# A change to a kernel

A Trainium2 kernel in Tile. Each change is traced through the code before it is run; then its result is given, and at the end why.

## The inputs

From the reference program:

~~~python
D_MODEL = 1024
BATCH = 1
SEQ = 1024
DEPTH = 2
CTX_LEN = 256
GRID_W = 64
ROPE_BASE = 10000.0
NORM_EPS = 1e-6
NEG_INF = -1e30
A_HEADS = 8
A_KV_HEADS = 2
A_HEAD_DIM = 64
A_WIDTH = A_HEADS * A_HEAD_DIM
A_KV_WIDTH = A_KV_HEADS * A_HEAD_DIM
WINDOW = 128
A_BLOCK = 128
B_GROUPS = 8
B_WIDTH = D_MODEL // 2
B_GROUP_DIM = B_WIDTH // B_GROUPS
CHUNK = 128
EVEN_MIX = A_WIDTH + B_WIDTH
EVEN_SPLITS = [A_WIDTH, A_WIDTH + A_KV_WIDTH, A_WIDTH + 2 * A_KV_WIDTH,
               A_WIDTH + 2 * A_KV_WIDTH + B_WIDTH, A_WIDTH + 2 * A_KV_WIDTH + 2 * B_WIDTH]
EVEN_IN = A_WIDTH + 2 * A_KV_WIDTH + 2 * B_WIDTH + EVEN_MIX
C_HEADS = 16
C_NOPE = 64
C_ROPE = 32
C_V = 64
Q_RANK = 256
KV_RANK = 128
C_WIDTH = C_HEADS * C_V
ODD_SPLITS = [Q_RANK, Q_RANK + KV_RANK, Q_RANK + KV_RANK + C_ROPE]
ODD_IN = Q_RANK + KV_RANK + C_ROPE + C_WIDTH
Q_BLOCK = 128
N_EVEN = (DEPTH + 1) // 2
N_ODD = DEPTH // 2
kernel_name = 'hybrid_dit_window_gmlp_mla'
_drawn_inputs = setup_inputs
def setup_inputs(seed: int = 0) -> dict:
    key = jax.random.key(seed)
    ks = jax.random.split(key, 24)
    f32 = jnp.float32
    def nrm(k, shape, s=1.0):
        return jax.random.normal(k, shape, f32) * s
    def w(k, shape, fan_in, g=1.0):
        return nrm(k, shape, g * fan_in ** -0.5)
    def gain(k, shape):
        return 1.0 + nrm(k, shape, 0.05)
    return {
        'x': nrm(ks[0], (BATCH, SEQ, D_MODEL)),
        'c': nrm(ks[1], (BATCH, D_MODEL)),
        'ctx': nrm(ks[2], (BATCH, CTX_LEN, D_MODEL)),
        'c_ctx': nrm(ks[3], (D_MODEL,)),
        'norm_g': gain(ks[4], (DEPTH, D_MODEL)),
        'w_ada': w(ks[5], (DEPTH, D_MODEL, 3 * D_MODEL), D_MODEL, 0.5),
        'b_ada': nrm(ks[6], (DEPTH, 3 * D_MODEL), 0.02),
        'w_in0': w(ks[7], (N_EVEN, D_MODEL, EVEN_IN), D_MODEL),
        'sink0': nrm(ks[8], (N_EVEN, A_HEADS), 0.5),
        'gm_ln_g': gain(ks[9], (N_EVEN, B_WIDTH)),
        'gm_ln_b': nrm(ks[10], (N_EVEN, B_WIDTH), 0.02),
        'gm_ws': w(ks[11], (N_EVEN, B_GROUPS, CHUNK, CHUNK), CHUNK),
        'gm_bs': 1.0 + nrm(ks[12], (N_EVEN, B_GROUPS, CHUNK), 0.02),
        'w_out0': w(ks[13], (N_EVEN, EVEN_MIX, D_MODEL), EVEN_MIX),
        'w_in1': w(ks[14], (N_ODD, D_MODEL, ODD_IN), D_MODEL),
        'q_norm': gain(ks[15], (N_ODD, Q_RANK)),
        'w_qb': w(ks[16], (N_ODD, Q_RANK, C_HEADS * (C_NOPE + C_ROPE)), Q_RANK),
        'kv_norm': gain(ks[17], (N_ODD, KV_RANK)),
        'w_kvb': w(ks[18], (N_ODD, KV_RANK, C_HEADS * (C_NOPE + C_V)), KV_RANK),
        'w_out1': w(ks[19], (N_ODD, C_WIDTH, D_MODEL), C_WIDTH),
        'final_g': gain(ks[20], (D_MODEL,)),
    }
def setup_inputs(seed=0):
    import zlib
    import numpy as np
    out = dict(_drawn_inputs(seed))
    spreads = {}
    factors = {'ctx': 6.076,
     'norm_g': 4.853,
     'b_ada': 4.366,
     'sink0': 8.0,
     'gm_ln_g': 8.0,
     'gm_ln_b': 8.0,
     'gm_bs': 8.0,
     'q_norm': 8.0,
     'w_qb': 3.225,
     'kv_norm': 8.0}
    for name, (base, spread) in spreads.items():
        noise = np.random.default_rng([zlib.crc32(name.encode()), seed]).standard_normal(out[name].shape)
        drawn = base * np.exp(spread * noise) if base else spread * noise
        out[name] = __import__('jax').numpy.asarray(drawn.astype(out[name].dtype))
    for name, factor in factors.items():
        out[name] = (out[name] * factor).astype(out[name].dtype)
    return out
~~~

## The kernel

This version passes the check below. Parts that the changes do not touch are left out, as marked.

~~~python
from contextlib import ExitStack
import concourse.bass as bass
import concourse.tile as tile
from concourse import mybir
from concourse.masks import make_identity
F32 = mybir.dt.float32
F32R = mybir.dt.float32r
BF16 = mybir.dt.bfloat16
AF = mybir.ActivationFunctionType
ALU = mybir.AluOpType
AX = mybir.AxisListType
PSUM = bass.MemoryType.PSUM
DRAM = bass.MemoryType.DRAM
P = 128
D = 1024
KC = D // P
TL = 1024
TC = 256
T = TL + TC
NT = T // P
NTL = TL // P
GROUPS = [(0, 512), (512, 512), (1024, 256)]
EPS = 1e-6
NEG = -1e30
PTS = 5
class Kernel:
    def __init__(self, tc, ins, out):
        self.tc = tc
        self.nc = tc.nc
        self.i = ins
        self.out = out
        self.n = 0
        self.loads = []
    def nm(self, s):
        self.n += 1
        return f"{s}_{self.n}"
    def pool(self, es, name, bufs=1, **kw):
        return es.enter_context(self.tc.tile_pool(name=name, bufs=bufs, **kw))
    def t(self, pool, shape, dt, tag, bufs=None):
        kw = {} if bufs is None else {"bufs": bufs}
        return pool.tile(shape, dt, tag=tag, name=self.nm(tag), **kw)
    def wide(self):
        return self.t(self.ps, [P, 1024], F32, "s", bufs=2)
    def bank(self):
        return self.t(self.ps, [P, 512], F32, "b", bufs=self.banks)
    def open_psum(self):
        self.es_ps = ExitStack()
        self.ps = self.pool(self.es_ps, "ps", space=PSUM)
        self.banks = 4
    def hi(self, eng, hi, src):
        nc = self.nc
        if eng == "A":
            nc.scalar.copy(hi, src)
        elif eng == "V":
            nc.vector.tensor_copy(hi, src)
        else:
            nc.gpsimd.tensor_copy(hi, src)
    def lo(self, eng, lo, src, hi):
        e = self.nc.vector if eng == "V" else self.nc.gpsimd
        e.tensor_tensor(lo, src, hi.bitcast(F32), op=ALU.subtract)
    def mm3(self, out, ah, al, bh, bl, start, stop):
        mm = self.nc.tensor.matmul
        mm(out, lhsT=ah, rhs=bh, start=start, stop=False)
        mm(out, lhsT=ah, rhs=bl, start=False, stop=False)
        mm(out, lhsT=al, rhs=bh, start=False, stop=stop)
    def rstd(self, v, n):
        nc = self.nc
        r = self.t(self.small, [P, n], F32, "rs_r", bufs=4)
        w = self.t(self.small, [P, n], F32, "rs_w", bufs=4)
        nc.gpsimd.tensor_tensor(r, v, self.mhalf[:, 0:n], op=ALU.pow)
        nc.vector.tensor_tensor(w, r, r, op=ALU.mult)
        nc.vector.tensor_tensor(w, w, v, op=ALU.mult)
        nc.vector.tensor_scalar(w, w, -0.5, 1.5, op0=ALU.mult, op1=ALU.add)
        nc.vector.tensor_tensor(r, r, w, op=ALU.mult)
        return r
    def rms(self, ss, n, width):
        v = self.t(self.small, [P, n], F32, "rs_v", bufs=4)
        self.nc.vector.tensor_scalar(v, ss, 1.0 / width, EPS, op0=ALU.mult, op1=ALU.add)
        return self.rstd(v, n)
    def load(self, out, src):
        ins = self.nc.sync.dma_start(out, src)
        for prev in self.loads[-2:]:
            self.tc.add_manual_dep(ins.ins, prev.name,
                                   mybir.DependencyInfo(mybir.DependencyClass.NoSync, mybir.DependencyReason.DATA),
                                   reason="load order")
        self.loads.append(ins.ins)
        return ins
    def raw(self, src, shape, load=None):
        r = self.t(self.rawp, [P, D], F32, "raw", bufs=2)
        n = 1
        for s in shape[1:]:
            n *= s
        v = r[:, 0:n]
        if len(shape) == 3:
            v = v.rearrange("p (a b) -> p a b", a=shape[1])
        (load or self.nc.sync.dma_start)(v, src)
        return v
    def wblock(self, pool, src, kc=KC, eng=("A", "G"), load=None):
        raw = self.raw(src, [P, kc, P], load)
        step = min(4, kc)
        out = []
        for k in range(0, kc, step):
            h = self.t(pool, [P, step, P], F32R, "w_hi", bufs=4)
            l = self.t(pool, [P, step, P], F32R, "w_lo", bufs=4)
            self.hi(eng[0], h, raw[:, k:k + step])
            self.lo(eng[1], l, raw[:, k:k + step], h)
            out += [(h[:, j], l[:, j]) for j in range(step)]
        return out
    def project(self, w, xh, xl, g0, gn):
        ps = self.bank()[:, 0:gn]
        for _ in self.project_steps(ps, w, xh, xl, g0, gn, len(w)):
            pass
        return ps
    def project_steps(self, ps, w, xh, xl, g0, gn, step):
        for k, (wh, wl) in enumerate(w):
            self.mm3(ps, wh, wl, xh[:, k, g0:g0 + gn], xl[:, k, g0:g0 + gn], k == 0, k == len(w) - 1)
            if k % step == step - 1 and k < len(w) - 1:
                yield
    def silu2(self, out, ps):
        nc = self.nc
        nc.scalar.activation(out, ps, AF.Tanh, scale=0.5)
        nc.vector.scalar_tensor_tensor(out, out, 1.0, ps, op0=ALU.add, op1=ALU.mult)
    def run(self):
        nc = self.nc
        with ExitStack() as es:
# ... lines 126 to 130 left out
            self.ident = cp.tile([P, P], F32, name="ident")
            make_identity(nc, self.ident)
            self.ones = cp.tile([P, 64], F32, name="ones")
            nc.vector.memset(self.ones, 1.0)
            self.identb = cp.tile([P, P], BF16, name="identb")
            nc.vector.tensor_copy(self.identb, self.ident)
            self.mhalf = cp.tile([P, 16], F32, name="mhalf")
            nc.vector.memset(self.mhalf, -0.5)
            self.m_prev = cp.tile([P, P], BF16, name="m_prev")
            self.m_next = cp.tile([P, P], BF16, name="m_next")
# ... lines 141 to 144 left out
            self.q_d = dr.tile([512, T], F32, name="q_d")
            self.u_d = dr.tile([512, T], F32, name="u_d")
            self.y_d = dr.tile([D, T], F32, name="y_d")
            self.c_d = dr.tile([D, TL], F32, name="c_d")
            self.x1_d = dr.tile([TL, D], F32, name="x1_d")
            self.g1_d = dr.tile([D, TL], F32, name="g1_d")
            self.pe_d = dr.tile([512, TL], F32, name="pe_d")
            self.s_d = dr.tile([8, 2, TL], F32, name="s_d")
            self.r_d = dr.tile([8, 2, TL], F32, name="r_d")
            self.gate_d = dr.tile([4, 2, 512], F32, name="gate_d")
            self.aT = [cp.tile([P, 2, KC], F32, name=f"aT{l}") for l in range(2)]
            self.sT = [cp.tile([P, 2, KC], F32, name=f"sT{l}") for l in range(2)]
# ... lines 157 to 162 left out
    def ada_setup(self, load):
        nc, i, cp = self.nc, self.i, self.cp
        cc = cp.tile([P, KC, 2], F32, name="cc")
        load(cc, i["ccT"])
        self.ng = cp.tile([P, 2, KC], F32, name="ng")
        load(self.ng, i["ngT"])
        self.bt = self.wap.tile([P, 3, 512], F32, name="bt", bufs=1)
        nc.gpsimd.memset(self.bt, 0.0)
        self.cs = cp.tile([P, KC, 32], F32, name="cs")
        nc.vector.memset(self.cs, 0.0)
        th = cp.tile([P, KC, 2], F32, name="cth")
        nc.scalar.activation(th, cc, AF.Tanh, scale=0.5)
        nc.vector.tensor_scalar(th, th, 0.5, 0.5, op0=ALU.mult, op1=ALU.add)
        nc.vector.tensor_tensor(self.cs[:, :, 0:2], th, cc, op=ALU.mult)
    def ada_step(self, bank, k, ps, load=None):
        nc, i = self.nc, self.i
        for h in range(2):
            wa = self.t(self.wap, [P, D], F32, "wa")
            layer, c0 = (bank, h * D) if bank < 2 else (h, 2 * D)
            (load or nc.sync.dma_start)(wa, i["w_ada"][layer, k * P:(k + 1) * P, c0:c0 + D])
            for g in (2 * h, 2 * h + 1):
                nc.tensor.matmul(ps[32 * g:32 * g + 32, 0:512], lhsT=self.cs[:, k, :],
                                 rhs=wa[:, (g % 2) * 512:(g % 2 + 1) * 512], start=k == 0, stop=k == KC - 1)
    def ada_end(self, bank, ps):
# ... lines 187 to 198 left out
        for r in range(2):
# ... lines 200 to 203 left out
            nc.vector.tensor_copy(v(self.sT[bank][:, r]), w(0))
    def gate_tile(self, pool, layer, r):
        g = self.t(pool, [P, 2, 512], F32, "gate_bc", bufs=1)
        for h in range(2):
            self.nc.sync.dma_start(g[:, h], self.gate_d[2 * layer + h, r].partition_broadcast(P))
        return g
    def layer0_in(self):
        nc, i = self.nc, self.i
        es_h = ExitStack()
        hp = self.pool(es_h, "hT0")
        hh = hp.tile([P, KC, T], F32R, name="h0h")
        hl = hp.tile([P, KC, T], F32R, name="h0l")
# ... lines 216 to 220 left out
        self.vt = kp.tile([P, NT, P], F32, name="vt")
        self.kk = [[kp.tile([P, T], F32R, name=f"k{a}{b}") for a in "hl"] for b in range(2)]
# ... lines 223 to 226 left out
        def load(g0, gn):
            xs = []
            for j in range(gn // P):
                x = self.t(xp, [P, D], F32, "x", bufs=5)
                load_(x, i["xs"][g0 + j * P:g0 + (j + 1) * P, :])
                xs.append(x)
            return xs
        def norm(xs):
            n = len(xs)
            ss = self.t(self.small, [P, 4], F32, "ss")
            for j, x in enumerate(xs):
                junk = self.t(xp, [P, D], BF16, "junk", bufs=1)
                nc.scalar.activation(junk, x, AF.Square, accum_out=ss[:, j:j + 1])
            r = self.rms(ss[:, 0:n], n, D)
            for j in range(n):
                nc.vector.tensor_scalar_mul(xs[j], xs[j], r[:, j:j + 1])
        def flip(xs, c, tp):
            for j, x in enumerate(xs):
                nc.tensor.transpose(tp[:, j * P:(j + 1) * P], x[:, c * P:(c + 1) * P], self.ident)
            return tp
        def modulate(g0, gn, c, tp):
            rr = 0 if g0 < TL else 1
            hf = self.t(xp, [P, 512], F32, "hf", bufs=3)
            nc.scalar.activation(hf[:, :gn], tp[:, :gn], AF.Identity,
                                 bias=self.sT[0][:, rr, c:c + 1], scale=self.aT[0][:, rr, c:c + 1])
            self.hi("V", hh[:, c, g0:g0 + gn], hf[:, :gn])
            self.lo("V" if c % 2 else "G", hl[:, c, g0:g0 + gn], hf[:, :gn], hh[:, c, g0:g0 + gn])
# ... lines 254 to 281 left out
        ca = rp.tile([P, TL], F32, name="ca", bufs=1)
        sa = rp.tile([P, TL], F32, name="sa", bufs=1)
# ... lines 284 to 287 left out
        def qk(w, dst, g0, gn):
            ps = self.project(w, hh, hl, g0, gn)
            d = dst[:, g0:g0 + gn]
            nc.scalar.copy(d, ps)
            if g0 < TL:
                sh = self.t(xp, [P, 512], F32, "hf", bufs=3)
                nc.vector.stream_shuffle(sh, d, swap)
                nc.gpsimd.tensor_tensor(d, d, ca[:, g0:g0 + gn], op=ALU.mult)
                nc.vector.tensor_tensor(sh, sh, sa[:, g0:g0 + gn], op=ALU.mult)
                nc.vector.tensor_tensor(d, d, sh, op=ALU.add)
        ada = [(b, k) for b in (1, 2) for k in range(KC)]
        def ada_steps(n):
            for _ in range(n):
                if not ada:
                    return
                b, k = ada.pop(0)
                if k == 0:
                    self.ada_ps = self.bank()
                self.ada_step(b, k, self.ada_ps)
                if k == KC - 1:
                    self.ada_end(b, self.ada_ps)
# ... lines 309 to 338 left out
        sg = bp.tile([P, 4, T], F32, name="sg")
        es_m = ExitStack()
        mp = self.pool(es_m, "mp", bufs=2, side="right")
        vwh = mp.tile([P, KC, 640], F32R, name="vwh", bufs=1)
        vwl = mp.tile([P, KC, 640], F32R, name="vwl", bufs=1)
        wsT = mp.tile([P, 8, P], F32, name="wsT", bufs=1)
        lng = mp.tile([P, 512], F32, name="lng", bufs=1)
        lnb = mp.tile([P, 512], F32, name="lnb", bufs=1)
        bsb = mp.tile([P, 4, P], F32, name="bsb", bufs=1)
# ... lines 348 to 361 left out
        def spatial(t, z):
            tp = self.bank()
            for g in range(8):
                o = tp[64 * (g % 2):64 * (g % 2) + 64, (g // 2) * P:(g // 2 + 1) * P]
                nc.tensor.matmul(o, lhsT=z[:, g * 64:(g + 1) * 64], rhs=wsT[:, g], start=True, stop=True)
            tv = tp.rearrange("p (a b) -> p a b", a=4)
            nc.vector.tensor_tensor(tv, tv, bsb, op=ALU.add)
            u = sg[:, :, t * P:(t + 1) * P]
            nc.vector.tensor_tensor(u, u, tv, op=ALU.mult)
            nc.sync.dma_start(self.u_d[:, t * P:(t + 1) * P].rearrange("(a p) c -> p a c", p=P), u)
# ... lines 372 to 405 left out
        self.ya = {}
        def gate(j, kind):
            if kind == "a":
                w = wa0 if j == 0 else self.wblock(wp, i["w0"][13 + j])
# ... lines 410 to 429 left out
        for _ in gate(0, "a"):
# ... lines 431 to 434 left out
        for n, _ in enumerate(self.attention0(ap)):
# ... lines 436 to 442 left out
    def load_wo(self):
        self.es_wo = ExitStack()
        wop = self.pool(self.es_wo, "wo")
        self.woh = wop.tile([P, KC, D], F32R, name="woh")
        self.wol = wop.tile([P, KC, D], F32R, name="wol")
        for k in range(KC):
            raw = self.raw(self.i["w_out0"][k * P:(k + 1) * P, :], [P, D])
            self.hi("A", self.woh[:, k], raw)
            self.lo("G", self.wol[:, k], raw, self.woh[:, k])
    def attention0(self, ap):
        nc, i = self.nc, self.i
        scale = 64 ** -0.5
        nsink = ap.tile([P, 8], F32, name="nsink", bufs=1)
        nc.sync.dma_start(nsink, i["sink"].partition_broadcast(P))
        sink = ap.tile([P, 8], F32, name="sink", bufs=1)
        nc.vector.tensor_copy(sink, nsink)
        nc.vector.tensor_scalar_mul(nsink, nsink, -1.0)
        def queries(hp):
            qf = self.t(ap, [P, T], F32, "qf", bufs=1)
            nc.sync.dma_start(qf, self.q_d[hp * P:(hp + 1) * P, :])
            out = []
            for e in range(2):
                r, o = slice(64 * e, 64 * e + 64), slice(64 - 64 * e, 128 - 64 * e)
                qs = self.t(ap, [P, T], F32R, "qs", bufs=3)
                self.hi("A", qs[r], qf[r])
                self.lo("V", qs[o], qf[r], qs[r])
                out.append(qs)
            return out
# ... lines 471 to 503 left out
        def back(p, tiles):
            n = len(tiles)
            pt = self.t(ap, [P, 5, P], F32, "pt")
            for a in range(0, n, 4):
                m = min(4, n - a)
                tp = self.bank()
                for j in range(m):
                    nc.tensor.transpose(tp[:, j * P:(j + 1) * P], p[:, (a + j) * P:(a + j + 1) * P], self.ident)
                e = nc.scalar.copy if a == 0 else nc.vector.tensor_copy
                e(pt[:, a:a + m], tp[:, 0:m * P].rearrange("p (a b) -> p a b", a=m))
            return pt
        def av(hp, qt, pts, tiles, acc):
            o = (qt % 2) * P
            for j, kt in enumerate(tiles):
                for e in range(2):
                    nc.tensor.matmul(acc[64 * e:64 * e + 64, o:o + P],
                                     lhsT=self.vt[:, kt, (hp // 2) * 64:(hp // 2) * 64 + 64],
                                     rhs=pts[e][:, j], start=j == 0, stop=j == len(tiles) - 1)
            if qt % 2:
                cols = slice((qt - 1) * P, (qt + 1) * P)
                y = self.ya[hp][:, cols]
                nc.vector.scalar_tensor_tensor(y, acc[:, 0:2 * P], 0.5, y, op0=ALU.mult, op1=ALU.mult)
                nc.sync.dma_start(self.y_d[hp * P:(hp + 1) * P, cols], y)
        pend, pts, accs = [], {}, {}
        def finish(u):
            hp, qt, e, p, tiles = u
            pts[e] = back(p, tiles)
            if e == 1:
                if qt % 2 == 0:
                    accs[0] = self.bank()
                av(hp, qt, pts, tiles, accs[0])
        qn = queries(0)
        for hp in range(4):
            qss = qn
            for qt in range(NT):
                for e in range(2):
                    p, tiles = front(2 * hp + e, qt, qss[e], self.kk[hp // 2])
                    pend.append((hp, qt, e, p, tiles))
                    if len(pend) > 2:
                        finish(pend.pop(0))
                    if hp < 3 and qt == NT - 2 and e == 0:
                        qn = queries(hp + 1)
                    yield
        while pend:
            finish(pend.pop(0))
    def layer0_out(self):
        nc, i = self.nc, self.i
        es = ExitStack()
        op = self.pool(es, "out0", bufs=2)
        gates = {}
        def front(t):
            r = 0 if t < NTL else 1
            if r not in gates:
                gates[r] = self.gate_tile(op, 0, r)
            yf = self.t(op, [P, KC, P], F32, "yf")
            nc.sync.dma_start(yf, self.y_d[:, t * P:(t + 1) * P].rearrange("(k p) c -> p k c", p=P))
            yh = self.t(op, [P, KC, P], F32R, "yh")
            yl = self.t(op, [P, KC, P], F32R, "yl")
            self.hi("A", yh, yf)
            self.lo("V", yl, yf, yh)
            x = self.t(op, [P, D], F32, "x", bufs=3)
            nc.sync.dma_start(x, i["xs"][t * P:(t + 1) * P, :])
            ps = self.wide()
            for h in range(2):
                cols = slice(h * 512, (h + 1) * 512)
                for k in range(KC):
                    self.mm3(ps[:, cols], yh[:, k], yl[:, k], self.woh[:, k, cols], self.wol[:, k, cols],
                             k == 0, k == KC - 1)
            ss = self.t(self.small, [P, 2], F32, "ss1")
# ... lines 573 to 581 left out
        def back(t, x, ss):
            r = self.rms(ss[:, 0:1], 1, D)
            rr = 0 if t < NTL else 1
            nc.vector.tensor_scalar_mul(x, x, r[:, 0:1])
            for c0 in range(0, KC, 4):
                tp = self.bank()
                hf = self.t(op, [P, 4, P], F32, "hf")
                for c in range(c0, c0 + 4):
                    nc.tensor.transpose(tp[:, (c % 4) * P:(c % 4 + 1) * P], x[:, c * P:(c + 1) * P], self.ident)
                for c in range(c0, c0 + 4):
                    nc.scalar.activation(hf[:, c % 4], tp[:, (c % 4) * P:(c % 4 + 1) * P], AF.Identity,
                                         bias=self.sT[1][:, rr, c:c + 1], scale=self.aT[1][:, rr, c:c + 1])
                dh = self.h1h[:, c0:c0 + 4, t * P:(t + 1) * P]
                self.hi("V", dh, hf)
                self.lo("G", self.h1l[:, c0:c0 + 4, t * P:(t + 1) * P], hf, dh)
        prev = None
        for t in range(NT):
            cur = (t, *front(t))
            if t == 0:
                self.es_at.close()
                self.es_h1 = ExitStack()
                hp = self.pool(self.es_h1, "hT1", side="right")
                self.h1h = hp.tile([P, KC, T], F32R, name="h1h")
                self.h1l = hp.tile([P, KC, T], F32R, name="h1l")
# ... lines 606 to 608 left out
        back(*prev)
        es.close()
        self.es_wo.close()
    def layer1_in(self):
        nc, i = self.nc, self.i
        self.es_l1 = ExitStack()
        lp = self.pool(self.es_l1, "lat")
        self.qnh = lp.tile([P, 2, TL], F32R, name="qnh")
        self.qnl = lp.tile([P, 2, TL], F32R, name="qnl")
        self.kvh = lp.tile([P, T], F32R, name="kvh")
        self.kvl = lp.tile([P, T], F32R, name="kvl")
        self.pk = lp.tile([P, T], F32, name="pk")
        qn = lp.tile([P, 2], F32, name="qn")
        kn = lp.tile([P, 1], F32, name="kn")
        gp = self.pool(self.es_h1, "g1", bufs=2, side="right")
        es_r = ExitStack()
        rp = self.pool(es_r, "r1", bufs=2, side="right")
        cct = rp.tile([P, TL], F32, name="cct", bufs=1)
        sct = rp.tile([P, TL], F32, name="sct", bufs=1)
        def gates(js):
            for j in js:
                w = self.wblock(gp, i["w1g"][j])
                for g0, gn in GROUPS[:2]:
                    ps = self.project(w, self.h1h, self.h1l, g0, gn)
                    gg = self.t(gp, [P, 512], F32, "gg")
                    self.silu2(gg, ps)
                    nc.sync.dma_start(self.g1_d[j * P:(j + 1) * P, g0:g0 + gn], gg)
        gates([0, 1])
        es = ExitStack()
        ip = self.pool(es, "in1", bufs=2)
        wh = ip.tile([P, KC, 416], F32R, name="w1h", bufs=1)
        wl = ip.tile([P, KC, 416], F32R, name="w1l", bufs=1)
        for k in range(KC):
            raw = self.raw(i["w1a"][k * P:(k + 1) * P, 0:416], [P, 416])
            self.hi("A", wh[:, k], raw)
            self.lo("V", wl[:, k], raw, wh[:, k])
        nc.sync.dma_start(cct, i["cc"])
        nc.sync.dma_start(sct, i["sc"])
# ... lines 647 to 649 left out
        def transposes(g0, gn, toks):
            n = gn // P
            srcs = ([(0, P), (P, 2 * P)] if g0 < TL else []) + [(256, 384), (320, 416)]
            for a, b in srcs:
                m = b - a
# ... lines 655 to 659 left out
                if a < 256:
                    c = a // P
                    nc.scalar.mul(f[:, :gn], tp[:, :gn], qn[:, c:c + 1])
                    self.hi("V", self.qnh[:, c, cols], f[:, :gn])
                    self.lo("V", self.qnl[:, c, cols], f[:, :gn], self.qnh[:, c, cols])
                elif a == 256:
                    nc.scalar.mul(f[:, :gn], tp[:, :gn], kn[:, 0:1])
                    self.hi("V", self.kvh[:, cols], f[:, :gn])
                    self.lo("V", self.kvl[:, cols], f[:, :gn], self.kvh[:, cols])
                else:
                    r = slice(64, 96)
                    pk = self.pk[r, cols]
                    nc.scalar.copy(pk, tp[r, :gn])
                    if g0 < TL:
                        nc.vector.stream_shuffle(f[r, :gn], pk, swap)
                        nc.vector.tensor_tensor(pk, pk, cct[r, cols], op=ALU.mult)
                        nc.vector.tensor_tensor(f[r, :gn], f[r, :gn], sct[r, cols], op=ALU.mult)
                        nc.vector.tensor_tensor(pk, pk, f[r, :gn], op=ALU.add)
        prev = None
        for g0, gn in GROUPS:
            toks = []
            c0 = 0 if g0 < TL else 160
            for j in range(gn // P):
                t0 = g0 + j * P
                ps = self.bank()
                for k in range(KC):
                    self.mm3(ps[:, c0:416], self.h1h[:, k, t0:t0 + P], self.h1l[:, k, t0:t0 + P],
                             wh[:, k, c0:416], wl[:, k, c0:416], k == 0, k == KC - 1)
                tok = self.t(ip, [P, 416], F32, "tok", bufs=6)
                nc.scalar.copy(tok[:, c0:416], ps[:, c0:416])
                ss = self.t(self.small, [P, 2], F32, "ss2")
                v = self.t(self.small, [P, 2], F32, "v2")
                junk = self.t(ip, [P, 256], F32, "junk", bufs=1)
                if g0 < TL:
                    nc.scalar.activation(junk, tok[:, 0:256], AF.Square, accum_out=ss[:, 0:1])
                    nc.vector.tensor_scalar(v[:, 0:1], ss[:, 0:1], 1.0 / 256, EPS, op0=ALU.mult, op1=ALU.add)
                else:
                    nc.vector.memset(v[:, 0:1], 1.0)
                nc.scalar.activation(junk[:, 0:P], tok[:, 256:384], AF.Square, accum_out=ss[:, 1:2])
                nc.vector.tensor_scalar(v[:, 1:2], ss[:, 1:2], 1.0 / 128, EPS, op0=ALU.mult, op1=ALU.add)
                r = self.rstd(v, 2)
                if g0 < TL:
                    nc.vector.tensor_scalar_mul(tok[:, 0:256], tok[:, 0:256], r[:, 0:1])
                nc.vector.tensor_scalar_mul(tok[:, 256:384], tok[:, 256:384], r[:, 1:2])
                toks.append(tok)
            if prev:
                transposes(*prev)
            prev = (g0, gn, toks)
        gates([2])
        transposes(*prev)
        es.close()
        def rope(g):
            w = self.wblock(gp, i["wq_p"][g], kc=2, eng=("V", "G"))
# ... lines 713 to 723 left out
        for j in range(4):
            if j < 2:
                gates([3 + j])
            rope(j)
        es_r.close()
        self.open_attention1()
        gates([5])
        self.prep_first()
        gates(range(6, 8))
        self.es_h1.close()
    def open_attention1(self):
        nc = self.nc
        self.es_c1 = ExitStack()
        k1 = self.pool(self.es_c1, "c1keep")
        self.kring = [[(k1.tile([P, T], F32R, name=f"kh0{e}"), k1.tile([P, T], F32R, name=f"kl0{e}"))
                       for e in range(2)]]
        self.vpool = [k1]
        self.es_c1t = ExitStack()
        self.c1 = self.pool(self.es_c1t, "c1temp", bufs=2)
        self.qpool = [self.c1]
        self.kpe(0)
    def kpe(self, par):
        for kh, kl in self.kring[par]:
            self.hi("A", kh[64:96], self.pk[64:96])
            self.lo("V", kl[64:96], self.pk[64:96], kh[64:96])
    def prep_first(self):
        self.v4, self.wq, self.pq = {}, {}, {}
        for p in (self.prep_v(0), self.prep_pair(0), self.prep_q(0, 0)):
            for _ in p:
                pass
    QG = 256
    def prep_v(self, g):
        nc, i, c1 = self.nc, self.i, self.c1
        yield
        cols = slice(g * 256, (g + 1) * 256)
        raw = self.raw(i["wkv_v"][:, cols], [P, 256])
        wvh = self.t(c1, [P, 256], F32R, "wvh", bufs=1)
        wvl = self.t(c1, [P, 256], F32R, "wvl", bufs=1)
        self.hi("A", wvh, raw)
        self.lo("V", wvl, raw, wvh)
        yield
        for a in range(0, NT, 2):
            tp = self.bank()
            for b in range(2):
                kt = slice((a + b) * P, (a + b + 1) * P)
                self.mm3(tp[:, b * 256:(b + 1) * 256], self.kvh[:, kt], self.kvl[:, kt], wvh, wvl, True, True)
            yield
            if a == 0:
                v4 = self.t(self.vpool[g % 2], [P, NT, 256], F32, "v4", bufs=1)
                self.v4[g] = v4
            nc.scalar.copy(v4[:, a:a + 2], tp.rearrange("p (a b) -> p a b", a=2))
            yield
    def prep_pair(self, hp):
        nc, i, c1 = self.nc, self.i, self.c1
        yield
        w = self.wblock(c1, i["wkv_k"][:, hp * P:(hp + 1) * P].unsqueeze(1), kc=1, eng=("V", "G"))
        self.wq[hp] = self.wblock(c1, i["wq_n"][hp], kc=2, eng=("V", "G"))
        yield
        ring = self.kring[hp % 2]
        kvh, kvl = self.kvh.unsqueeze(1), self.kvl.unsqueeze(1)
        for g0, gn in GROUPS:
            ps = self.project(w, kvh, kvl, g0, gn)
            yield
            c = slice(g0, g0 + gn)
            src = [ps[64 * e:64 * e + 64] for e in range(2)]
            for e in range(2):
                nc.scalar.copy(ring[e][0][0:64, c], src[e])
            for e in range(2):
                nc.vector.tensor_tensor(ring[e][1][0:64, c], src[e], ring[e][0][0:64, c].bitcast(F32), op=ALU.subtract)
            yield
    def prep_q(self, hp, qg):
        nc = self.nc
        pool = self.qpool[qg % len(self.qpool)]
        cols = slice(qg * self.QG, (qg + 1) * self.QG)
        pe = self.t(self.c1, [P, 2, self.QG], F32, "pe", bufs=2)
        nc.sync.dma_start(pe[64:96], self.pe_d[64 * hp:64 * hp + 64, cols].rearrange("(e p) c -> p e c", e=2))
        tp = self.bank()
        w = self.wq[hp]
        for k in range(2):
            self.mm3(tp[:, 0:self.QG], *w[k], self.qnh[:, k, cols], self.qnl[:, k, cols], k == 0, k == 1)
        yield
        qh = self.t(pool, [P, 2, self.QG], F32R, "qh", bufs=1)
        ql = self.t(pool, [P, 2, self.QG], F32R, "ql", bufs=1)
        src = [tp[64 * e:64 * e + 64, 0:self.QG] for e in range(2)]
        for e in range(2):
            nc.scalar.copy(qh[0:64, e], src[e])
        for e in range(2):
            nc.vector.tensor_tensor(ql[0:64, e], src[e], qh[0:64, e].bitcast(F32), op=ALU.subtract)
        self.hi("A", qh[64:96], pe[64:96])
        self.lo("G", ql[64:96], pe[64:96], qh[64:96])
        self.pq[(hp, qg)] = [(qh[:, e], ql[:, e]) for e in range(2)]
        yield
    def layer1_attention(self):
        nc, i = self.nc, self.i
        scale = 96 ** -0.5
        QG = self.QG
        self.es_c2 = ExitStack()
        self.k2 = k2 = self.pool(self.es_c2, "c2keep", side="right")
        self.kring.append([(k2.tile([P, T], F32R, name=f"kh1{e}"), k2.tile([P, T], F32R, name=f"kl1{e}"))
                           for e in range(2)])
        self.vpool.append(k2)
        es = ExitStack()
        c2 = self.pool(es, "c2temp", bufs=2, side="right")
        self.qpool.append(c2)
        self.kpe(1)
        self.es_ps.close()
        self.es_ps = ExitStack()
        self.ps = self.pool(self.es_ps, "psC", space=PSUM)
        self.banks = 2
        units = [(hp, qg, e) for hp in range(8) for qg in range(TL // QG) for e in range(2)]
        N = len(units)
        cur, pts, accs, folds = {}, {}, {}, {}
        def scores(n, a):
            hp, qg, e = units[n]
            (qh, ql), (kh, kl) = self.pq[(hp, qg)][e], self.kring[hp % 2][e]
            if a == 0:
                pts[n] = self.t(k2, [P, NT, QG], F32, "pt", bufs=PTS)
            s = self.t(self.ps, [P, 512], F32, "s", bufs=4)
            for b in range(2):
                c = slice((a + b) * P, (a + b + 1) * P)
                self.mm3(s[:, b * QG:(b + 1) * QG], kh[0:96, c], kl[0:96, c], qh[0:96], ql[0:96], True, True)
            nc.scalar.copy(pts[n][:, a:a + 2], s.rearrange("p (a b) -> p a b", a=2))
        def maxima(n, a):
            v = pts[n][:, a:a + 2]
            if a == 2:
                cur[n] = self.t(c2, [P, 2, QG], F32, "mx", bufs=2)
                nc.vector.tensor_tensor(cur[n], v, pts[n][:, 0:2], op=ALU.max)
            else:
                nc.vector.tensor_tensor(cur[n], v, cur[n], op=ALU.max)
            if a == NT - 2:
                nc.vector.tensor_tensor(cur[n][:, 0], cur[n][:, 0], cur[n][:, 1], op=ALU.max)
        def maximum(n):
            mx = cur[n]
            tp = self.t(self.ps, [P, 512], F32, "tm", bufs=1)
            for j in range(2):
                nc.tensor.transpose(tp[:, j * P:(j + 1) * P], mx[:, 0, j * P:(j + 1) * P], self.ident)
            st = self.t(c2, [P, 2], F32, "stC", bufs=2)
            nc.vector.reduce_max(st, tp[:, 0:QG].rearrange("p (a b) -> p a b", a=2), axis=AX.X)
            cur[n] = (tp, st)
        def spread(n):
            tp, st = cur[n]
            for j in range(2):
                nc.tensor.transpose(tp[:, QG + j * P:QG + (j + 1) * P], st[:, j:j + 1].broadcast_to([P, P]), self.ident)
            cur[n] = mb = self.t(c2, [P, QG], F32, "mb", bufs=2)
            nc.scalar.copy(mb, tp[:, QG:2 * QG])
        def shift(n, a):
            mv = cur[n].unsqueeze(1).broadcast_to([P, 2, QG])
            v = pts[n][:, a:a + 2]
            (nc.vector if a in SHIFT_V else nc.gpsimd).tensor_tensor(v, v, mv, op=ALU.subtract)
        def exponent(n, a, b):
            nc.scalar.activation(pts[n][:, a:b], pts[n][:, a:b], AF.Exp, scale=scale)
        def fold(n, eng):
            pt = pts[n]
            if eng == "V":
                folds[n, 0] = g = self.t(c2, [P, 2, QG], F32, "half", bufs=1)
                nc.vector.tensor_tensor(g, pt[:, 0:2], pt[:, 2:4], op=ALU.add)
                return
            folds[n] = f = self.t(c2, [P, 2, QG], F32, "fold", bufs=3)
            nc.gpsimd.tensor_tensor(f, pt[:, 6:8], pt[:, 8:10], op=ALU.add)
            nc.gpsimd.tensor_tensor(f, f, pt[:, 4:6], op=ALU.add)
            nc.gpsimd.tensor_tensor(f, f, folds.pop((n, 0)), op=ALU.add)
        def av(m, k0, k1):
            hp, qg, _ = units[2 * m]
            if k0 == 0:
                accs[m] = self.t(self.ps, [P, 512], F32, "acc", bufs=1)
            for kt in range(k0, k1):
                for e in range(2):
                    vc = ((2 * hp + e) % 4) * 64
                    nc.tensor.matmul(accs[m][64 * e:64 * e + 64, 0:QG], lhsT=self.v4[hp // 2][:, kt, vc:vc + 64],
                                     rhs=pts[2 * m + e][:, kt], start=kt == 0, stop=kt == NT - 1)
        def sums(m):
            for j in range(2):
                for e in range(2):
                    nc.tensor.matmul(accs[m][64 * e:64 * e + 64, QG:2 * QG], lhsT=self.ones, rhs=folds[2 * m + e][:, j],
                                     start=j == 0, stop=j == 1)
        def gated(m):
            hp, qg, _ = units[2 * m]
            acc = accs.pop(m)
            rows, cols = slice(hp * P, (hp + 1) * P), slice(qg * QG, (qg + 1) * QG)
            gt = self.t(c2, [P, QG], F32, "gt", bufs=2)
            nc.sync.dma_start(gt, self.g1_d[rows, cols])
            sm = self.t(c2, [P, QG], F32, "sm", bufs=1)
            nc.scalar.copy(sm, acc[:, QG:2 * QG])
            nc.sync.dma_start(self.s_d[hp, :, cols], sm[0:P:64])
            nc.vector.scalar_tensor_tensor(gt, acc[:, 0:QG], 0.5, gt, op0=ALU.mult, op1=ALU.mult)
            nc.sync.dma_start(self.c_d[rows, cols], gt)
        def invert(hp):
            v = self.t(c2, [P, 16], F32, "rec", bufs=2)
            flat = lambda d: d[hp].rearrange("e (p c) -> (e p) c", c=16)
            nc.sync.dma_start(v, flat(self.s_d))
            yield
            yield
            nc.vector.reciprocal(v, v)
            nc.sync.dma_start(flat(self.r_d), v)
        K, V = (0, 1, 3, 5, 8, 9, 11, 13), (0, 2, 4, 6, 8, 10)
        def plan(n):
            s, hp = n % 16, n // 8
            if s == 0:
                self.values = self.prep_v(hp // 2 + 1) if hp < 6 else iter(())
            if s % 8 == 0 and hp < 7:
                self.pairs = self.prep_pair(hp + 1)
            out = []
            if s % 8 == 6:
                if hp < 7:
                    out.append(self.prep_q(hp + 1, 0))
            elif s % 2 == 0:
                out.append(self.prep_q(hp, s % 8 // 2 + 1))
            if s in K and hp < 7:
                out.append(self.pairs)
            if s in V:
                out.append(self.values)
            return out
        SHIFT_V = (6, 8, 4)
        preps, inv = [], iter(())
        E = mybir.EngineType
        with self.tc.manual_schedule(engines={E.PE, E.Activation, E.DVE, E.Pool}):
            for n in range(N + 5):
                m = (n - 3) // 2
                odd = n % 2
                work = 0 <= m < N // 2
                new, old = n < N, 1 <= n <= N
                if new:
                    scores(n, 0)
                    scores(n, 2)
                if old:
                    maximum(n - 1)
                if new:
                    maxima(n, 2)
                if odd and m > 0:
                    sums(m - 1)
                for p in preps:
                    next(p, None)
                if odd and m > 0:
                    gated(m - 1)
                    if m % 4 == 0:
                        inv = invert(m // 4 - 1)
                    next(inv, None)
                if new:
                    scores(n, 4)
                    scores(n, 6)
                if old:
                    spread(n - 1)
                    for a in (6, 8, 4, 2, 0):
                        shift(n - 1, a)
                if new:
                    scores(n, 8)
                    for a in (4, 6, 8):
                        maxima(n, a)
                if old:
                    exponent(n - 1, 6, 10)
                    exponent(n - 1, 4, 6)
                    exponent(n - 1, 0, 4)
                if 2 <= n <= N + 1:
                    fold(n - 2, "V")
                    fold(n - 2, "G")
                preps = plan(n) if new else []
                for p in preps:
                    next(p, None)
                if work:
                    av(m, *((0, 5) if odd else (5, NT)))
                if n in (N - 5, N - 4, N - 3):
                    self.load_wo1(n - N + 5, n - N + 6)
            for _ in inv:
                pass
        self.es_ps.close()
        self.open_psum()
        es.close()
        self.es_c1t.close()
        self.load_wo1(3, 8)
    def load_wo1(self, k0, k1):
        if k0 == 0:
            self.wo1 = []
        ring = [t for r in self.kring for t in r]
        for k in range(k0, k1):
            if k in (0, 1):
                h, l = ring[k]
            elif k in (3, 4):
                h, l = ring[k - 1]
            else:
                pool, tag, bufs = (self.vpool[0], "v4", 1) if k == 2 else (self.k2, "pt", PTS)
                w = self.t(pool, [P, 2, D], F32R, tag, bufs=bufs)
                h, l = w[:, 0], w[:, 1]
            h, l = h[:, 0:D], l[:, 0:D]
            raw = self.raw(self.i["w_out1"][k * P:(k + 1) * P, :], [P, D])
            self.hi("A", h, raw)
            self.lo("G" if k < 3 else "V", l, raw, h)
            self.wo1.append((h, l))
    def layer1_out(self):
        nc, i = self.nc, self.i
        es = ExitStack()
        op = self.pool(es, "out1", bufs=2)
        gate = self.gate_tile(op, 1, 0)
        fg = op.tile([P, D], F32, name="fg", bufs=1)
        nc.sync.dma_start(fg, i["final_g"].partition_broadcast(P))
        for t in range(NTL):
            yf = self.t(op, [P, KC, P], F32, "yf")
            nc.sync.dma_start(yf, self.c_d[:, t * P:(t + 1) * P].rearrange("(k p) c -> p k c", p=P))
            rt = self.t(op, [P, KC, P], F32, "rt", bufs=1)
            for e in range(2):
                nc.sync.dma_start(rt[64 * e:64 * e + 64],
                                  self.r_d[:, e, t * P:(t + 1) * P].partition_broadcast(64))
            nc.vector.tensor_tensor(yf, yf, rt, op=ALU.mult)
            yh = self.t(op, [P, KC, P], F32R, "yh")
            yl = self.t(op, [P, KC, P], F32R, "yl")
            self.hi("A", yh, yf)
            self.lo("V", yl, yf, yh)
            x = self.t(op, [P, D], F32, "x", bufs=2)
            nc.sync.dma_start(x, self.x1_d[t * P:(t + 1) * P, :])
            ps = self.wide()
            ss = self.t(self.small, [P, 2], F32, "ss1")
            for h in range(2):
                cols = slice(h * 512, (h + 1) * 512)
                for k, (wh, wl) in enumerate(self.wo1):
                    self.mm3(ps[:, cols], yh[:, k], yl[:, k], wh[:, cols], wl[:, cols], k == 0, k == KC - 1)
                nc.vector.tensor_tensor(ps[:, cols], ps[:, cols], gate[:, h], op=ALU.mult)
                nc.vector.tensor_tensor(x[:, cols], x[:, cols], ps[:, cols], op=ALU.add)
                nc.scalar.activation(ps[:, cols], x[:, cols], AF.Square, accum_out=ss[:, h:h + 1])
            nc.vector.tensor_tensor(ss[:, 0:1], ss[:, 0:1], ss[:, 1:2], op=ALU.add)
            r = self.rms(ss[:, 0:1], 1, D)
            o = self.t(op, [P, D], F32, "o", bufs=2)
            nc.vector.scalar_tensor_tensor(o, x, r[:, 0:1], fg, op0=ALU.mult, op1=ALU.mult)
            nc.sync.dma_start(self.out[t * P:(t + 1) * P, :], o)
        es.close()
        self.es_c2.close()
        self.es_c1.close()
        self.es_l1.close()
def _layout(inputs):
    import numpy as np
    g = {k: np.asarray(v) for k, v in inputs.items()}
    a = {}
    a["xs"] = np.concatenate([g["x"][0], g["ctx"][0]], axis=0)
    col = lambda v: v.reshape(KC, P).T
    a["ccT"] = np.stack([col(g["c"][0]), col(g["c_ctx"])], axis=-1)
    a["ngT"] = np.stack([col(g["norm_g"][0]), col(g["norm_g"][1])], axis=1)
    b = g["b_ada"].reshape(2, 6, 512)
    banks = [[b[0, j] for j in range(4)], [b[1, j] for j in range(4)], [b[0, 4], b[0, 5], b[1, 4], b[1, 5]]]
    a["bada"] = np.stack([np.stack([np.stack([rows[j] for rows in banks])] * 2) for j in range(4)])
    a["w_ada"] = g["w_ada"]
    w = g["w_in0"][0]
    starts = ([768 + 128 * j for j in range(4)] + [1792 + 512 + 128 * j for j in range(4)] + [512]
              + [128 * j for j in range(4)] + [1792 + 128 * j for j in range(4)])
    blk = lambda m, s, kc: m[:, s:s + P].reshape(kc, P, P).transpose(1, 0, 2)
    a["w0"] = np.stack([blk(w, s, KC) for s in starts])
    a["wv"] = np.concatenate([w[:, 640:768], w[:, 1280:1792]], axis=1).reshape(KC, P, 640)
    a["wsT"] = g["gm_ws"][0].transpose(2, 0, 1)
    a["ln_g"] = g["gm_ln_g"][0]
    a["ln_b"] = g["gm_ln_b"][0]
    a["bs"] = g["gm_bs"][0].reshape(4, 2, P).transpose(1, 0, 2)
    a["sink"] = g["sink0"][0]
    a["w_out0"] = g["w_out0"][0]
    w = g["w_in1"][0]
    a["w1a"] = w[:, 0:416]
    a["w1g"] = np.stack([blk(w, 416 + 128 * j, KC) for j in range(8)])
    a["qnT"] = g["q_norm"][0].reshape(2, P).T
    a["kvnT"] = g["kv_norm"][0].reshape(1, P).T
    w = g["w_qb"][0].reshape(256, 16, 96)
    wn = w[:, :, 0:64].reshape(256, 1024)
    wp = w[:, :, 64:96].reshape(256, 512)
    a["wq_n"] = np.stack([blk(wn, 128 * j, 2) for j in range(8)])
    a["wq_p"] = np.stack([blk(wp, 128 * j, 2) for j in range(4)])
    w = g["w_kvb"][0].reshape(128, 16, 128)
    a["wkv_k"] = w[:, :, 0:64].reshape(128, 1024)
    a["wkv_v"] = w[:, :, 64:128].reshape(128, 1024)
    a["w_out1"] = g["w_out1"][0]
    a["final_g"] = g["final_g"]
    tok = np.arange(TL)
    pos = np.stack([tok // 64, tok % 64]).astype(np.float32)
    for names, hd in ((("ca", "sa"), 64), (("cc", "sc"), 32)):
        half = hd // 4
        dim = np.arange(P) % hd
        inv = (10000.0 ** (-np.arange(half, dtype=np.float32) / np.float32(half))).astype(np.float32)
        ang = pos[dim // (2 * half)] * inv[dim % half][:, None]
        sign = np.where(dim % (2 * half) < half, -1.0, 1.0).astype(np.float32)[:, None]
        a[names[0]] = np.cos(ang).astype(np.float32)
        a[names[1]] = (np.sin(ang) * sign).astype(np.float32)
    return {k: np.ascontiguousarray(v, dtype=np.float32) for k, v in a.items()}
def kernel(**inputs):
# ... lines 1101 to 1105 left out
    for name, a in _layout(inputs).items():
        arrays[f"in_{name}_dram"] = a
        ins[name] = nc.dram_tensor(f"in_{name}_dram", a.shape, mybir.dt.from_np(a.dtype), kind="ExternalInput").ap()
    out = nc.dram_tensor("out_0_dram", (TL, D), F32, kind="ExternalOutput").ap()
    with tile.TileContext(nc, schedule_with_timeline_sim=True) as tc:
        Kernel(tc, ins, out).run()
    r = run_bass_kernel_spmd(nc, [arrays], core_ids=[0])
    return r.results[0]["out_0_dram"].reshape(1, TL, D)
~~~

## The check

Each version is built for the chip and then run in the instruction-level simulator with its race detector on. The run must end, and the outputs must be finite and agree with the reference within bounds. A version can fail by a data race, a semaphore race, a deadlock, NaN or inf, wrong values, a read of memory that it has not written, or a refusal by the build. The simulator fills memory that was never written with NaN and refuses most reads of bytes that still belong to an earlier tile. Tile gives a tile its slot at its first write; tiles of one tag take their slots in the order in which the code first writes them, while other ready work may be reordered; a deadlock over slots is found when the kernel is built. The race detector takes semaphore waits and drains, with what follows from them, as order. Queue order serves between TensorE's matmuls and transposes, except in the row-tile case below; on another engine it does not order a compute instruction's write after an earlier compute instruction's read, whatever the distance. It also counts as data races, when nothing orders them, two engines on one PSUM bank and 32-partition quadrant, reads included; two matmuls from different row tiles of one tiling mode into one bank and quadrant; and two Pool instructions in which different Q7 cores both read or both write the same 16 partitions, the cores being counted from each operand's start partition. A wait on an engine's compute instruction covers its earlier compute instructions. Most reads of SBUF or PSUM bytes last written under another tensor's name are refused, padding included.

## Change 1, to the kernel above

~~~diff
--- before.py
+++ after.py
@@ -822,7 +822,10 @@
         self.kring.append([(k2.tile([P, T], F32R, name=f"kh1{e}"), k2.tile([P, T], F32R, name=f"kl1{e}"))
                            for e in range(2)])
         self.vpool.append(k2)
+        self.wo1 = {}
+        self.o1 = self.pool(self.es_c2, "o1", side="right")
         es = ExitStack()
+        pp = self.pool(es, "ptp", bufs=PTS, side="right")
         c2 = self.pool(es, "c2temp", bufs=2, side="right")
         self.qpool.append(c2)
         self.kpe(1)
@@ -837,7 +840,7 @@
             hp, qg, e = units[n]
             (qh, ql), (kh, kl) = self.pq[(hp, qg)][e], self.kring[hp % 2][e]
             if a == 0:
-                pts[n] = self.t(k2, [P, NT, QG], F32, "pt", bufs=PTS)
+                pts[n] = self.t(pp, [P, NT, QG], F32, "pt")
             s = self.t(self.ps, [P, 512], F32, "s", bufs=4)
             for b in range(2):
                 c = slice((a + b) * P, (a + b + 1) * P)
@@ -907,14 +910,16 @@
             nc.sync.dma_start(self.s_d[hp, :, cols], sm[0:P:64])
             nc.vector.scalar_tensor_tensor(gt, acc[:, 0:QG], 0.5, gt, op0=ALU.mult, op1=ALU.mult)
             nc.sync.dma_start(self.c_d[rows, cols], gt)
-        def invert(hp):
-            v = self.t(c2, [P, 16], F32, "rec", bufs=2)
-            flat = lambda d: d[hp].rearrange("e (p c) -> (e p) c", c=16)
-            nc.sync.dma_start(v, flat(self.s_d))
-            yield
+        def invert(hp, c0, c1):
+            n = (c1 - c0) // 64
+            v = self.t(c2, [P, 16], F32, "rec", bufs=2)[:, 0:n]
+            flat = lambda d: d[hp, :, c0:c1].rearrange("e (p c) -> e p c", c=n)
+            for e in range(2):
+                nc.sync.dma_start(v[64 * e:64 * e + 64], flat(self.s_d)[e])
             yield
             nc.vector.reciprocal(v, v)
-            nc.sync.dma_start(flat(self.r_d), v)
+            for e in range(2):
+                nc.sync.dma_start(flat(self.r_d)[e], v[64 * e:64 * e + 64])
         K, V = (0, 1, 3, 5, 8, 9, 11, 13), (0, 2, 4, 6, 8, 10)
         def plan(n):
             s, hp = n % 16, n // 8
@@ -955,9 +960,11 @@
                     next(p, None)
                 if odd and m > 0:
                     gated(m - 1)
+                    next(inv, None)
                     if m % 4 == 0:
-                        inv = invert(m // 4 - 1)
-                    next(inv, None)
+                        inv = invert(m // 4 - 1, 0, TL) if m < N // 2 else invert(7, 768, TL)
+                    elif m > 28:
+                        inv = invert(7, (m - 29) * 256, (m - 28) * 256)
                 if new:
                     scores(n, 4)
                     scores(n, 6)
@@ -981,40 +988,46 @@
                     next(p, None)
                 if work:
                     av(m, *((0, 5) if odd else (5, NT)))
-                if n in (N - 5, N - 4, N - 3):
-                    self.load_wo1(n - N + 5, n - N + 6)
+                if n == N - 3:
+                    self.es_c1t.close()
+                    self.es_wx = ExitStack()
+                    self.wxp = self.pool(self.es_wx, "wx")
+                if N - 6 <= n < N + 1:
+                    self.load_wo1((0, 1, 2, 5, 6, 3, 4)[n - N + 6])
+                if n == N:
+                    self.out_start()
             for _ in inv:
                 pass
+            self.load_wo1(7)
         self.es_ps.close()
         self.open_psum()
         es.close()
-        self.es_c1t.close()
-        self.load_wo1(3, 8)
-    def load_wo1(self, k0, k1):
-        if k0 == 0:
-            self.wo1 = []
+    def load_wo1(self, k):
         ring = [t for r in self.kring for t in r]
-        for k in range(k0, k1):
-            if k in (0, 1):
-                h, l = ring[k]
-            elif k in (3, 4):
-                h, l = ring[k - 1]
-            else:
-                pool, tag, bufs = (self.vpool[0], "v4", 1) if k == 2 else (self.k2, "pt", PTS)
-                w = self.t(pool, [P, 2, D], F32R, tag, bufs=bufs)
-                h, l = w[:, 0], w[:, 1]
-            h, l = h[:, 0:D], l[:, 0:D]
-            raw = self.raw(self.i["w_out1"][k * P:(k + 1) * P, :], [P, D])
-            self.hi("A", h, raw)
-            self.lo("G" if k < 3 else "V", l, raw, h)
-            self.wo1.append((h, l))
+        if k in (0, 1):
+            h, l = ring[k]
+        elif k in (3, 4):
+            h, l = ring[k - 1]
+        else:
+            pool, tag, bufs = {2: (self.vpool[0], "v4", 1), 7: (self.vpool[1], "v4", 1)}.get(k) or (self.wxp, "wx", 2)
+            w = self.t(pool, [P, 2, D], F32R, tag, bufs=bufs)
+            h, l = w[:, 0], w[:, 1]
+        h, l = h[:, 0:D], l[:, 0:D]
+        raw = self.raw(self.i["w_out1"][k * P:(k + 1) * P, :], [P, D])
+        self.hi("A", h, raw)
+        self.lo("G" if k in (0, 1, 2) else "V", l, raw, h)
+        self.wo1[k] = (h, l)
+    def out_start(self):
+        nc = self.nc
+        self.gate1 = self.gate_tile(self.o1, 1, 0)
+        self.fg = self.t(self.o1, [P, D], F32, "fg")
+        nc.sync.dma_start(self.fg, self.i["final_g"].partition_broadcast(P))
     def layer1_out(self):
         nc, i = self.nc, self.i
         es = ExitStack()
         op = self.pool(es, "out1", bufs=2)
-        gate = self.gate_tile(op, 1, 0)
-        fg = op.tile([P, D], F32, name="fg", bufs=1)
-        nc.sync.dma_start(fg, i["final_g"].partition_broadcast(P))
+        ORDER = (0, 1, 2, 5, 6, 3, 4, 7)
+        gate, fg = self.gate1, self.fg
         for t in range(NTL):
             yf = self.t(op, [P, KC, P], F32, "yf")
             nc.sync.dma_start(yf, self.c_d[:, t * P:(t + 1) * P].rearrange("(k p) c -> p k c", p=P))
@@ -1033,8 +1046,9 @@
             ss = self.t(self.small, [P, 2], F32, "ss1")
             for h in range(2):
                 cols = slice(h * 512, (h + 1) * 512)
-                for k, (wh, wl) in enumerate(self.wo1):
-                    self.mm3(ps[:, cols], yh[:, k], yl[:, k], wh[:, cols], wl[:, cols], k == 0, k == KC - 1)
+                for n, k in enumerate(ORDER):
+                    wh, wl = self.wo1[k]
+                    self.mm3(ps[:, cols], yh[:, k], yl[:, k], wh[:, cols], wl[:, cols], n == 0, n == KC - 1)
                 nc.vector.tensor_tensor(ps[:, cols], ps[:, cols], gate[:, h], op=ALU.mult)
                 nc.vector.tensor_tensor(x[:, cols], x[:, cols], ps[:, cols], op=ALU.add)
                 nc.scalar.activation(ps[:, cols], x[:, cols], AF.Square, accum_out=ss[:, h:h + 1])
@@ -1045,6 +1059,7 @@
             nc.sync.dma_start(self.out[t * P:(t + 1) * P, :], o)
         es.close()
         self.es_c2.close()
+        self.es_wx.close()
         self.es_c1.close()
         self.es_l1.close()
 def _layout(inputs):
~~~

### Trace

1. The hunks, in order.
 - Setup: `self.wo1` becomes a dict. Pool `o1` opens under `es_c2` (right side), and `ptp` (bufs 5) opens under `es`.
 - `scores`: "pt" moves from `k2` to `pp`.
 - `invert(hp, c0, c1)`: loads and stores a column range, one DMA per `e`, and has one yield where there were two.
 - The loop's inverse lines: `next(inv, None)` moves above the reassignment, and an `elif m > 28` is added.
 - End of loop: `es_c1t` closes at n == N-3, pool `wx` opens, `load_wo1(k)` is called singly, and `out_start` runs at n == N.
 - `load_wo1`: k 5 and 6 go to "wx", k 7 to `vpool[1]` "v4".
 - `layer1_out`: uses `ORDER`, `gate1`, `fg`; `es_wx` is closed.

2. Pool order and space. Does the extra 8192 bytes of `o1` fit?
 - Right side: c2keep 4*5120+10240 = 30720; o1 8192; ptp 5*10240 = 51200; c2temp about 21650 (mx 4096, mb 2048, half 2048, fold 6144, gt 2048, sm 1024, qh and ql 4096, small ones). Sum about 111760.
 - Left side: rawp 8192, printed constants about 3072, lat about 31760, c1keep 30720, c1temp 18432, plus small statistics, about 93200.
 - The total is near 204900 against about 208 KiB, about 8 KB spare. The pool lines of `run` are left out, so this is not exact, but nothing printed overruns.
 - Closing order is last-in first-out on each side: `ptp` and `c2temp` go with `es` before `es_c2` drops `o1`; out1 sits above wx, and wx above c1keep.

3. Is c1temp still in use when `self.es_c1t.close()` runs at n = 61 (N = 64)?
 - Unit 61 is (7, 2, 1), whose qh/ql come from `qpool[0]` = c1; its scores are issued earlier in the same trip. Units 62 and 63 are qg 3, from c2.
 - `prep_q(7, 3)` is planned at n = 60 and its second part runs in the middle of n = 61, reading "pe" and finishing there. `plan(61)` gives nothing from c1 since hp is 7, and `plan(62)` gives nothing.
 - wx needs 2*8192 = 16384 bytes, within c1temp's 18432. Its writes depend only on earlier instructions, so the slot wait closes.

4. The weight homes: n = 58..64 gives k = 0, 1, 2, 5, 6, 3, 4, then 7 after the loop.
 - k 0 and 1 take `kring[0]`, last read by hp 6 at n = 55.
 - k 2 takes the k1 "v4" slot, whose group 2 ends with m = 23, at n = 50.
 - k 3 at n = 63 takes `kring[1][0]`, last read by unit 62. k 4 at n = 64 takes `kring[1][1]`, last read by unit 63 at n = 63.
 - k 7 takes the k2 "v4" slot, read by `av(31, 5, NT)` at n = 66, which precedes it.
 - `ORDER` covers all eight k, with start at n == 0 and stop at n == 7. Every entry is written under its own name before use.

5. `out_start` at n = 64: the gate and `fg` tiles have one slot each in `o1` and are written by DMA before `layer1_out` reads them. `gate_d` is filled through `ada_end`, partly left out and unchanged. This closes.

6. Shapes in `invert`. For 0..1024, n = 16 and `flat(d)[e]` is [64, 16]; for a 256 range, n = 4 and it is [64, 4]. `v[64 * e:64 * e + 64]` matches both. The reciprocal runs in place on SBUF, on VectorE. The operands are legal.

7. Does every `invert` generator reach its second part? The first `next` issues the `s_d` loads and stops at the sole `yield`; the second runs `nc.vector.reciprocal(v, v)` and the stores to `r_d`. Advances happen once per odd n, n = 2m + 3.
 - m = 4: `inv = invert(0, 0, TL)`. m = 5: load. m = 6: reciprocal and store. m = 8 replaces a finished generator. Heads 0 to 5 close the same way.
 - m = 28: the `next` comes first, on the finished generator of hp 5; then 28 < 32 gives `inv = invert(6, 0, TL)`.
 - m = 29: `next(inv, None)` issues the loads of hp 6. Then 29 % 4 is 1 and `elif m > 28` holds, so `inv = invert(7, 0, 256)`. The hp 6 generator is dropped at its yield.

8. Could something else resume the dropped one? `inv` was its only reference; the only other consumer is `for _ in inv: pass`, which sees the last assignment. Discarding a suspended generator does not run the code after its yield. Following the rest:
 - m = 30: load of (7, 0, 256), then replaced by (7, 256, 512).
 - m = 31: load of (7, 256, 512), then replaced by (7, 512, 768).
 - m = 32 (n = 67): load of (7, 512, 768), then `m % 4 == 0` gives `invert(7, 768, TL)`.
 - After the loop, `for _ in inv` runs that last one fully.
 So `r_d[6]` in full and `r_d[7, :, 0:768]` receive no store.

9. Who else writes `r_d`? The printed lines write it only in `invert`. `layer1_out` at t = 0 reads `self.r_d[:, e, t * P:(t + 1) * P].partition_broadcast(64)` over all eight heads, columns 0..127. Rows hp 6 and 7 there were never written. The values then multiply `yf` in `nc.vector.tensor_tensor(yf, yf, rt, op=ALU.mult)`, so the fill of NaN would reach the output if the read itself were let through.

10. Weighing. Pool moves, weight slots and shapes close on the printed lines. The lost generators are fixed by Python control flow and occur on every schedule. The first meeting point is the `rt` load in `layer1_out` at t = 0, reading DRAM bytes that nothing wrote; NaN downstream is its consequence. The forecast is a read of memory never written, with NaN as the nearest alternative label.

Verdict before the run: it reads memory that it has not written, or goes out of bounds (chance of passing: 3 in 100).

### Result

The version produced NaN or inf.

~~~text
NonfiniteError: r_d_98 has 16384 nan elements, 25%
~~~

## Trying a fix

Steps 7 to 9 found it. `r_d_98` is `self.r_d`; the `rt` load of one `e` at t = 0 covers 64 * 8 * 128 = 65536 elements, and heads 6 and 7 give the 16384, or 25%. Every unfinished generator must be kept until its stores are issued.

~~~diff
--- before.py
+++ after.py
@@ -940,5 +940,5 @@
             return out
         SHIFT_V = (6, 8, 4)
-        preps, inv = [], iter(())
+        preps, inv = [], []
         E = mybir.EngineType
         with self.tc.manual_schedule(engines={E.PE, E.Activation, E.DVE, E.Pool}):
@@ -961,9 +961,10 @@
                 if odd and m > 0:
                     gated(m - 1)
-                    next(inv, None)
+                    for q in inv:
+                        next(q, None)
                     if m % 4 == 0:
-                        inv = invert(m // 4 - 1, 0, TL) if m < N // 2 else invert(7, 768, TL)
+                        inv.append(invert(m // 4 - 1, 0, TL) if m < N // 2 else invert(7, 768, TL))
                     elif m > 28:
-                        inv = invert(7, (m - 29) * 256, (m - 28) * 256)
+                        inv.append(invert(7, (m - 29) * 256, (m - 28) * 256))
                 if new:
                     scores(n, 4)
@@ -997,6 +998,7 @@
                 if n == N:
                     self.out_start()
-            for _ in inv:
-                pass
+            for q in inv:
+                for _ in q:
+                    pass
             self.load_wo1(7)
         self.es_ps.close()
~~~

Heads 0 to 6 and four quarters of head 7 now all reach their stores, the last two quarters finishing after the loop. The list advances the oldest first, so its reciprocal and stores precede the next load, and two `rec` slots suffice. No space is added. The remaining risk is a fault later in `layer1_out` that the NaN hid, such as in the reused weight homes, though the trace's checks of them hold. Chance of passing: 88 in 100.

The patched version passed the check.

The run confirms that once every generator is kept to its stores, the simulator reads no NaN; the patched version was not run on a chip. The patch cures the fault and gives up no part of the change: the column ranges and the order of the tail stay. `self.pairs` and `self.values` are rebound too, but get the 8 and 12 advances that they need, and each `prep_q` gets its two, so no other generator that `plan` hands out needs mending.

## Why change 1 failed

The deciding rule is Python's: a generator dropped at its yield never runs the lines after it. Each `invert` needs two advances, `next(inv, None)` gives one per odd n, and from m = 29 on `inv` is rebound at each odd n up to m = 32. A chip would be harmed too, since the stores are never issued and stale DRAM bytes would scale head 6 and the first 768 columns of head 7 (not run). The earlier kernel replaced `inv` only every fourth m, after the generator had finished.

The trace in hindsight. Steps 7 and 8 decided it, by running m = 28 to 32 and finding generators discarded at their yield; step 9 carried that to the `rt` load. In step 10 the words "The forecast is a read of memory never written" miss how it surfaces: the message counts NaN elements, at the read that step 10 names. Steps 7 to 9 hold. Step 2's total leans on pool lines of `run` left out, and step 5 on `ada_end`, partly left out. The patched version keeps the pools and weight homes and passes, which settles those doubts for the simulator.

To carry over. When a change makes generators in a single variable more often than they finish, count the advances each gets before it is rebound, and check that every range of the DRAM buffer it should store is stored before it is read.
